# A change to a kernel

A Trainium2 kernel in Tile for eight cores. Each change is traced through the code before it is run; then its result is given, and at the end why.

## The inputs

From the reference program:

~~~python
D_MODEL = 1024
BATCH = 1
SEQ = 512
DEPTH = 1
DEC_BATCH = 1
DEC_SEQ = 256
PAST_LEN = 128
HEAD_DIM = 64
N_HEADS_A = 8
N_HEADS_B = 4
N_HEADS_TOTAL = N_HEADS_A + N_HEADS_B
DILATED_BRANCHES = ((128, 1), (512, 4), (2048, 16))
A_WIDTH = N_HEADS_A * HEAD_DIM
B_QK_WIDTH = N_HEADS_B * 2 * HEAD_DIM
B_V_WIDTH = N_HEADS_B * 2 * HEAD_DIM
IN_WIDTH = 3 * A_WIDTH + 2 * B_QK_WIDTH + B_V_WIDTH
MIX_WIDTH = A_WIDTH + B_V_WIDTH
NUM_BUCKETS = 32
MAX_DISTANCE = 1024
Q_BLOCK = 128
N_KEYS = 128
N_EXPERTS = N_KEYS * N_KEYS
PEER_HEADS = 8
D_KEY = 256
D_KEY_HALF = D_KEY // 2
PEER_TOPK = 16
TOKEN_CHUNK = 128
NORM_EPS = 1e-6
NEG_INF = -1e30
ATTN_SCALE = HEAD_DIM ** -0.5
kernel_name = 'hymba_dilated_diff_peer_encoder'
_drawn_inputs = setup_float32
def setup_float32(seed: int = 0) -> dict:
    key = jax.random.key(0)
    ks = jax.random.split(key, 20)
    f32 = jnp.float32
    def gain(k, shape):
        return 1.0 + 0.01 * jax.random.normal(k, shape, f32)
    return {
        'x_prompt': jax.random.normal(ks[0], (BATCH, SEQ, D_MODEL), f32),
        'x_sample': jax.random.normal(ks[1], (DEC_BATCH, DEC_SEQ, D_MODEL), f32),
        'rel_bias': 0.1 * jax.random.normal(ks[2], (NUM_BUCKETS, N_HEADS_TOTAL), f32),
        'attn_norm_g': gain(ks[3], (DEPTH, D_MODEL)),
        'w_in': jax.random.normal(ks[4], (DEPTH, D_MODEL, IN_WIDTH), f32) * D_MODEL ** -0.5,
        'q_norm_a': gain(ks[5], (DEPTH, HEAD_DIM)),
        'k_norm_a': gain(ks[6], (DEPTH, HEAD_DIM)),
        'q_norm_b': gain(ks[7], (DEPTH, HEAD_DIM)),
        'k_norm_b': gain(ks[8], (DEPTH, HEAD_DIM)),
        'lambda_q1': 0.1 * jax.random.normal(ks[9], (DEPTH, HEAD_DIM), f32),
        'lambda_k1': 0.1 * jax.random.normal(ks[10], (DEPTH, HEAD_DIM), f32),
        'lambda_q2': 0.1 * jax.random.normal(ks[11], (DEPTH, HEAD_DIM), f32),
        'lambda_k2': 0.1 * jax.random.normal(ks[12], (DEPTH, HEAD_DIM), f32),
        'diff_norm_g': gain(ks[13], (DEPTH, 2 * HEAD_DIM)),
        'w_out': jax.random.normal(ks[14], (DEPTH, MIX_WIDTH, D_MODEL), f32) * MIX_WIDTH ** -0.5,
        'ffn_norm_g': gain(ks[15], (DEPTH, D_MODEL)),
        'peer_w_q': jax.random.normal(ks[16], (DEPTH, D_MODEL, PEER_HEADS * D_KEY), f32) * D_MODEL ** -0.5,
        'peer_sub_keys': jax.random.normal(ks[17], (DEPTH, 2, N_KEYS, D_KEY_HALF), f32) * D_KEY_HALF ** -0.5,
        'peer_u': jax.random.normal(ks[18], (DEPTH, N_EXPERTS, D_MODEL), f32) * D_MODEL ** -0.5,
        'peer_v': jax.random.normal(ks[19], (DEPTH, N_EXPERTS, D_MODEL), f32) * D_MODEL ** -0.5,
    }
def setup_float32(seed=0):
    import zlib
    import numpy as np
    out = dict(_drawn_inputs(seed))
    spreads = {}
    factors = {'attn_norm_g': 6.214,
     'q_norm_a': 8.0,
     'k_norm_a': 8.0,
     'q_norm_b': 8.0,
     'k_norm_b': 8.0,
     'lambda_q1': 7.3,
     'lambda_k1': 8.0,
     'diff_norm_g': 8.0,
     'ffn_norm_g': 8.0,
     'peer_w_q': 4.334,
     'peer_sub_keys': 4.288,
     'peer_u': 4.779,
     'peer_v': 4.278,
     'lambda_q2': 8.0,
     'lambda_k2': 8.0}
    for name, (base, spread) in spreads.items():
        noise = np.random.default_rng([zlib.crc32(name.encode()), seed]).standard_normal(out[name].shape)
        drawn = base * np.exp(spread * noise) if base else spread * noise
        out[name] = __import__('jax').numpy.asarray(drawn.astype(out[name].dtype))
    for name, factor in factors.items():
        out[name] = (out[name] * factor).astype(out[name].dtype)
    return out
def setup_inputs():
    return {k: jnp.asarray(v).astype(jnp.bfloat16) for k, v in setup_float32(0).items()}
~~~

## The kernel

This version passes the check below.

~~~python
import math
import numpy as np
import ml_dtypes
import concourse.bass as bass
from concourse import mybir
F32 = mybir.dt.float32
BF = mybir.dt.bfloat16
HF = mybir.dt.float16
I32 = mybir.dt.int32
ACT = mybir.ActivationFunctionType
ALU = mybir.AluOpType
AX = mybir.AxisListType
GROUPS = [list(range(8))]
NEG = -3.0e38
def input_shard_spec():
    return {}
def _bucket(d):
    n = np.abs(d)
    large = 8 + (
        np.log(np.maximum(n, 1).astype(np.float32) / np.float32(8))
        / np.float32(math.log(1024 / 8)) * np.float32(8)
    ).astype(np.int32)
    large = np.minimum(large, 15)
    return (d > 0).astype(np.int32) * 16 + np.where(n < 8, n, large)
def _consts():
    d = 512 - np.arange(1024)
    onehot = np.zeros((34, 1024), np.float32)
    onehot[_bucket(d), np.arange(1024)] = -1.0
    a = np.abs(d)
    cnt = (a <= 64) * 1.0 + ((d % 4 == 0) & (a <= 256)) + (d % 16 == 0)
    logc = np.where(cnt > 0, -np.log(np.maximum(cnt, 1)), 1e30).astype(np.float32)
    onehot[32] = logc.astype(ml_dtypes.bfloat16).astype(np.float32)
    onehot[33] = np.where(cnt > 0, logc - onehot[32], 0.0)
    ident = np.eye(128, dtype=np.float32)
    bf = ml_dtypes.bfloat16
    return onehot.astype(bf), ident.astype(bf)
ET = mybir.EngineType
def _bc(ap, shape):
    return ap.to_broadcast(list(shape))
def kernel(tc, ins, outs):
    nc = tc.nc
    V, S, G, T, Y = nc.vector, nc.scalar, nc.gpsimd, nc.tensor, nc.sync
    c_oh, c_id = _consts()
    d_oh = nc.inline_tensor(c_oh, name="c_oh")
    d_id = nc.inline_tensor(c_id, name="c_id")
    tv_d = nc.dram_tensor("tv_scratch", [2, 1024], F32)
    xs_d = nc.dram_tensor("xs_scratch", [16, 1024], HF)
    pid = nc.sync.partition_id()
    from contextlib import ExitStack
    es = ExitStack()
    P = es.enter_context(tc.tile_pool(name="pers", bufs=1))
    psm = es.enter_context(tc.psum_pool(name="psm", bufs=4))
    pst = es.enter_context(tc.psum_pool(name="pst", bufs=2))
    psa = es.enter_context(tc.psum_pool(name="psa", bufs=1))
    qs = ExitStack()
    W = qs.enter_context(tc.tile_pool(name="wqp", bufs=1, side="right"))
    w_q = W.tile([128, 8, 2048], BF, name="w_q")
    w_out = W.tile([128, 8, 1024], BF, name="w_out")
    ident = P.tile([128, 128], BF, name="ident")
    uT = P.tile([128, 16, 8, 128], BF, name="uT")
    XA = P.tile([128, 8, 768], HF, name="XA")
    ident16 = P.tile([128, 128], HF, name="ident16")
    early = ExitStack()
    E = early.enter_context(tc.tile_pool(name="early", bufs=1))
    E2 = early.enter_context(tc.tile_pool(name="early2", bufs=3))
    xs = ExitStack()
    EX = xs.enter_context(tc.tile_pool(name="xw", bufs=1, side="right"))
    EX2 = xs.enter_context(tc.tile_pool(name="xw2", bufs=2, side="right"))
    KT = (E.tile([128, 4, 4, 128], BF, name="KTp"), E.tile([128, 2, 4, 128], BF, name="KTs"))
    QT = (E.tile([128, 2, 4, 128], BF, name="QTp"), E.tile([128, 2, 2, 128], BF, name="QTs"))
    VV = E.tile([128, 6, 192], HF, name="VV")
    O = E.tile([128, 6, 192], F32, name="O")
    ALL = tc.manual_schedule(engines={ET.PE, ET.Activation, ET.DVE, ET.Pool, ET.SP})
    ALL.__enter__()
    uTf = uT[:].rearrange("p n k t -> p (n k t)")
    x_sb = uTf[:, 0:6144].rearrange("p (b c) -> p b c", b=6)
    w_raw = uTf[:, 6144:9728].rearrange("p (k c) -> p k c", k=8)
    junk = uTf[:, 10240:11264]
    x_own = uTf[0:96, 11264:12288]
    xT = XA[:].rearrange("p r m -> p (r m)").bitcast(BF).rearrange("p (b k t) -> p b k t", b=6, k=8)
    w_hi = EX.tile([128, 8, 256], BF, name="w_hi")
    w_lo = EX.tile([128, 8, 256], BF, name="w_lo")
    w_v = EX.tile([128, 8, 192], HF, name="w_v")
    tv = O[0:2].rearrange("p b c -> p (b c)")[:, 0:1024]
    oh = KT[1][0:34].rearrange("p a b t -> p (a b t)")[:, 0:1024]
    w3 = ins["w_in"][0].rearrange("(k p) c -> p k c", p=128)
    g8 = EX.tile([8, 128], BF, name="g8")
    rb = EX.tile([34, 2], BF, name="rb")
    g8b = EX.tile([8, 128], BF, name="g8b")
    gnb = EX.tile([128, 4, 64], BF, name="gnb")
    lam4 = EX.tile([96, 4, 64], BF, name="lam4")
    dgb = EX.tile([96, 128], BF, name="dgb")
    keys = EX.tile([128, 2, 128], BF, name="keys")
    def xload(blk):
        nme, r0 = ("x_prompt", blk * 128) if blk < 4 else ("x_sample", (blk - 4) * 128)
        Y.dma_start(out=x_sb[:, blk, :], in_=ins[nme][0, r0:r0 + 128, :])
    order = (0, 1, 2, 3, 4, 5)
    S.dma_start(out=ident[:], in_=d_id[:, :])
    S.dma_start(out=x_sb[:, order[0], :], in_=ins["x_prompt"][0, 0:128, :])
    S.dma_start(out=g8[:], in_=ins["attn_norm_g"][0].rearrange("(k p) -> k p", p=128))
    for (dst, base) in ((0, 0), (64, 512), (128, 1536), (192, 2048)):
        Y.dma_start(out=w_raw[:, :, dst:dst + 64], in_=w3[:, :, bass.ds(pid * 64 + base, 64)])
    xload(order[1])
    Y.dma_start(out=w_raw[:, :, 256:320], in_=w3[:, :, bass.ds(pid * 64 + 1024, 64)])
    Y.dma_start(out=w_raw[:, :, 320:448], in_=w3[:, :, bass.ds((pid // 2) * 128 + 2560, 128)])
    Y.dma_start(out=oh, in_=d_oh[:, :])
    Y.dma_start(out=rb[0:32, 0:1], in_=ins["rel_bias"][:, bass.ds(pid, 1)])
    Y.dma_start(out=rb[0:32, 1:2], in_=ins["rel_bias"][:, bass.ds((pid // 2) + 8, 1)])
    for i, nme in enumerate(("q_norm_a", "q_norm_b", "k_norm_a", "k_norm_b")):
        Y.dma_start(out=gnb[:, i, :], in_=ins[nme][0:1, :].partition_broadcast(128))
    for blk in order[2:]:
        xload(blk)
    Y.dma_start(out=g8b[:], in_=ins["ffn_norm_g"][0].rearrange("(k p) -> k p", p=128))
    Y.dma_start(out=x_own[0:64, :], in_=ins["x_prompt"][0, bass.ds(pid * 64, 64), :])
    Y.dma_start(out=x_own[64:96, :], in_=ins["x_sample"][0, bass.ds(pid * 32, 32), :])
    Y.dma_start(out=keys[:], in_=ins["peer_sub_keys"][0].rearrange("z n k -> n z k"))
    for i, nme in enumerate(("lambda_q1", "lambda_k1", "lambda_q2", "lambda_k2")):
        Y.dma_start(out=lam4[:, i, :], in_=ins[nme][0:1, :].partition_broadcast(96))
    Y.dma_start(out=dgb[:], in_=ins["diff_norm_g"][0:1, :].partition_broadcast(96))
    cneg = P.tile([128, 8], F32, name="cneg")
    G.memset(cneg[:], -0.5)
    G.memset(rb[32:34, 0:1], 1.0)
    G.memset(rb[32:34, 1:2], 0.0)
    iota_i = P.tile([128, 128], I32, name="iota_i")
    G.iota(iota_i[:], pattern=[[1, 128]], base=0, channel_multiplier=0)
    ones = P.tile([128, 128], F32, name="ones")
    G.memset(ones[:], 1.0)
    iota_f = EX.tile([128, 128], F32, name="iota_f")
    G.tensor_copy(out=iota_f[:], in_=iota_i[:])
    iota_r = P.tile([128, 128, 16], BF, name="iota_r")
    gT = E.tile([128, 16], F32, name="gT")
    def gtrans(src, c0):
        pg = pst.tile([128, 8], BF, name="tp")
        T.transpose(pg[:], src[:], ident[0:8, 0:8])
        V.tensor_copy(out=gT[:, c0:c0 + 8], in_=pg[:])
    def evac32(out, in_):
        V.tensor_scalar(out=out, in0=in_, scalar1=0, scalar2=None, op0=ALU.bitwise_or)
    ssx = E.tile([128, 6], F32, name="ssx")
    rsx = E.tile([128, 6], F32, name="rsx")
    epx = E.tile([128, 6], F32, name="epx")
    msx = E.tile([128, 6], F32, name="msx")
    xp = {}
    def xtrans(blk):
        pt = xp[blk] = pst.tile([128, 8, 128], BF, name="tp")
        for k in range(8):
            T.transpose(pt[:, k, :], x_sb[:, blk, k * 128:(k + 1) * 128], ident[:])
    def xevac(blk):
        evac32(xT[:, blk].rearrange("p k t -> p (k t)").bitcast(I32),
               xp[blk][:].rearrange("p k t -> p (k t)").bitcast(I32))
    def xstat(blk):
        S.activation(junk, x_sb[:, blk, :], ACT.Square, accum_out=ssx[:, blk:blk + 1])
        b = slice(blk, blk + 1)
        G.tensor_scalar(out=msx[:, b], in0=ssx[:, b], scalar1=1.0 / 1024, scalar2=1e-6, op0=ALU.mult, op1=ALU.add)
        G.tensor_scalar(out=epx[:, b], in0=msx[:, b], scalar1=1e-6, scalar2=None, op0=ALU.mult)
        G.tensor_tensor(out=rsx[:, b], in0=msx[:, b], in1=cneg[:, 0:1], op=ALU.pow)
    def rsqrt0(out, x):
        y = out.bitcast(I32)
        V.tensor_scalar(out=y, in0=x.bitcast(I32), scalar1=1, scalar2=None, op0=ALU.logical_shift_right)
        V.tensor_scalar(out=y, in0=y, scalar1=-1, scalar2=1597463007, op0=ALU.mult, op1=ALU.add)
    def newton(out, y0, x, shape):
        t = E2.tile(shape, F32, name="rs_t", bufs=1)
        for y in (y0, out):
            V.tensor_tensor(out=t[:], in0=y, in1=y, op=ALU.mult)
            V.scalar_tensor_tensor(out=t[:], in0=t[:], scalar=-0.5, in1=x, op0=ALU.mult, op1=ALU.mult)
            V.scalar_tensor_tensor(out=out, in0=t[:], scalar=1.5, in1=y, op0=ALU.add, op1=ALU.mult)
    gnf = EX.tile([128, 4, 64], F32, name="gnf")
    gg = EX.tile([128, 4, 64], F32, name="gg")
    pj, rqs, qks, tmps = {}, {}, {}, {}
    pv = {}
    def proj_qk(blk, k0=0, k1=8):
        if k0 == 0:
            pj[blk] = psm.tile([128, 256], F32, name="mm")
        for k in range(k0, k1):
            T.matmul(pj[blk][:], xT[:, blk, k, :], w_hi[:, k, :], start=(k == 0), stop=False)
            T.matmul(pj[blk][:], xT[:, blk, k, :], w_lo[:, k, :], start=False, stop=(k == 7))
    def proj_v(blk):
        pv[blk] = psm.tile([128, 192], F32, name="mm")
        for k in range(8):
            T.matmul(pv[blk][:], xT[:, blk, k, :], w_v[:, k, :], start=(k == 0), stop=(k == 7))
    def post_q1(blk):
        ps4 = pj[blk][:, 0:256].rearrange("p (g c) -> p g c", g=4)
        sq = EX2.tile([128, 4, 64], F32, name="sq")
        S.activation(sq[:], ps4, ACT.Square)
        ss = EX2.tile([128, 4], F32, name="ss")
        V.tensor_reduce(out=ss[:], in_=sq[:], axis=AX.X, op=ALU.add)
        s2 = EX2.tile([128, 4], F32, name="s2")
        G.tensor_scalar(out=s2[:], in0=ss[:], scalar1=1.0 / 64, scalar2=epx[:, blk:blk + 1], op0=ALU.mult, op1=ALU.add)
        rqs[blk] = EX2.tile([128, 4], F32, name="rq")
        G.tensor_tensor(out=rqs[blk][:], in0=s2[:], in1=cneg[:, 0:4], op=ALU.pow)
        tmps[blk] = EX2.tile([128, 4, 64], F32, name="qf")
        V.tensor_tensor(out=tmps[blk][:], in0=ps4, in1=gg[:], op=ALU.mult)
    def post_v(blk):
        S.activation(VV[:, blk, :], pv[blk][:], ACT.Copy, scale=rsx[:, blk:blk + 1])
    def post_q2(blk):
        qf = tmps[blk]
        V.tensor_tensor(out=qf[:], in0=qf[:], in1=_bc(rqs[blk][:].unsqueeze(2), [128, 4, 64]), op=ALU.mult)
        qf4 = qf[:].rearrange("p (a t) c -> p a t c", a=2)
        qk = qks[blk] = EX2.tile([128, 2, 6, 64], BF, name="qk")
        S.copy(out=qk[:, :, 0:4:2, :], in_=qf4)
        V.tensor_tensor(out=qk[:, :, 1:5:3, :], in0=qf4, in1=qk[:, :, 0:4:2, :], op=ALU.subtract)
        G.tensor_copy(out=qk[:, :, 3:6:2, :], in_=qk[:, :, 2:5:2, :])
    qp = {}
    def qktrans(blk):
        pt = qp[blk] = pst.tile([128, 6, 128], BF, name="tp")
        qkf = qks[blk][:].rearrange("p a s c -> p (a s c)")
        for s in range(6):
            T.transpose(pt[:, s, :], qkf[:, s * 128:(s + 1) * 128], ident[:])
    def qkevac(blk):
        pti = qp[blk][:].bitcast(I32)
        q, kb = (0, blk) if blk < 4 else (1, blk - 4)
        evac32(KT[q][:, kb].rearrange("p (a t) c -> p a t c", a=2).bitcast(I32),
               pti.rearrange("p (a t) c -> p a t c", a=2)[:, :, 1:3, :])
        ns, nb = (2, 4) if q == 0 else (4, 2)
        for a in range(2):
            evac32(QT[q][:, a].bitcast(I32).rearrange("p b (s j) -> p s b j", j=8)[:, ns * kb:ns * kb + ns],
                   pti[:, 3 * a, :].rearrange("p (s b j) -> p s b j", s=ns, b=nb))
    nlam = E.tile([96, 1], F32, name="nlam")
    dg = E.tile([96, 128], F32, name="dg")
    keysT = P.tile([128, 2, 128], BF, name="keysT")
    xoT = E.tile([128, 8, 96], BF, name="xoT")
    def consts1():
        lp = EX.tile([96, 2, 64], F32, name="lp")
        V.tensor_tensor(out=lp[:], in0=lam4[:, 0:4:2, :], in1=lam4[:, 1:4:2, :], op=ALU.mult)
        ls = EX.tile([96, 2], F32, name="ls")
        V.tensor_reduce(out=ls[:], in_=lp[:], axis=AX.X, op=ALU.add)
        le = EX.tile([96, 2], F32, name="le")
        S.activation(le[:], ls[:], ACT.Exp)
        V.scalar_tensor_tensor(out=nlam[:], in0=le[:, 1:2], scalar=-0.2, in1=le[:, 0:1], op0=ALU.add, op1=ALU.subtract)
        G.tensor_scalar(out=dg[:], in0=dgb[:], scalar1=0.8, scalar2=None, op0=ALU.mult)
    def consts2():
        gtrans(g8b, 8)
        pk = pst.tile([128, 2, 128], BF, name="tp")
        for z in range(2):
            T.transpose(pk[:, z, :], keys[:, z, :], ident[:])
        evac32(keysT[:].bitcast(I32), pk[:].bitcast(I32))
        po_ = pst.tile([128, 8, 96], BF, name="tp")
        for k in range(8):
            T.transpose(po_[:, k, :], x_own[:, k * 128:(k + 1) * 128], ident[0:96, 0:96])
        evac32(xoT[:].bitcast(I32), po_[:].bitcast(I32))
    tp_p = E.tile([128, 2, 560], F32, name="tp_p")
    tp_s = E.tile([128, 2, 272], F32, name="tp_s")
    NU = 6
    def toep(tile, a, n, o0, ln):
        v = tile[:, a, n - 1 - o0:n - o0]
        return bass.AP(v.tensor, v.offset, [list(v.ap[0]), [-1, ln]])
    units = [(0, u // 2, u % 2) for u in range(7)] + [(1, 0, 0), (0, 3, 1), (1, 0, 1), (1, 1, 0), (1, 1, 1)]
    SEQ = ((0, 512, 4, tp_p, 560), (512, 256, 2, tp_s, 272))
    st = {}
    def at_s(u):
        seq, b, a = units[u]
        t0, ln, nb, tpt, nT = SEQ[seq]
        qT = QT[seq][:, a, b, :]
        ps = psm.tile([128, 512], F32, name="mm")
        T.matmul(ps[:, 0:ln], qT, KT[seq][:, :, 2 * a, :], start=True, stop=False)
        T.matmul(ps[:, 0:ln], qT, KT[seq][:, :, 2 * a + 1, :], start=False, stop=True)
        sc = E2.tile([128, 512], F32, name="sc")
        mn = E2.tile([128, 1], F32, name="mn")
        o0 = (nb - 1 - b) * 16
        V.tensor_tensor_reduce(out=sc[:, 0:ln], in0=ps[:, 0:ln], in1=toep(tpt, a, nT, o0, ln), scale=1.0,
                               scalar=-NEG, op0=ALU.add, op1=ALU.min, accum_out=mn[:])
        pe = E2.tile([128, 512], HF, name="pe")
        z = E2.tile([128, 1], F32, name="z", bufs=4)
        S.activation(pe[:, 0:ln], sc[:, 0:ln], ACT.Exp, bias=mn[:], scale=-1.0, accum_out=z[:])
        st[u] = [pe, z]
    def at_t(u):
        seq, b, a = units[u]
        ln = SEQ[seq][1]
        pe, z = st[u]
        nk = ln // 128
        pt = pst.tile([128, 4, 128], HF, name="tp")
        for k in range(nk):
            T.transpose(pt[:, k, :], pe[:, k * 128:(k + 1) * 128], ident16[:])
        pT = E2.tile([128, 4, 128], HF, name="pT")
        evac32(pT[:, 0:nk, :].bitcast(I32), pt[:, 0:nk, :].bitcast(I32))
        rz = E2.tile([128, 1], F32, name="rz")
        V.reciprocal(out=rz[:], in_=z[:])
        st[u] = [pT, rz]
    def at_v(u):
        seq, b, a = units[u]
        t0, ln = SEQ[seq][0:2]
        nk = ln // 128
        pT, rz = st[u]
        w = 128 if a else 64
        c0 = 64 if a else 0
        po = psa.tile([128, 128], F32, name=f"y{u % 2}")
        for k in range(nk):
            T.matmul(po[:, 0:w], pT[:, k, :], VV[:, t0 // 128 + k, c0:c0 + w], start=(k == 0), stop=(k == nk - 1))
        S.activation(O[:, seq * 4 + b, c0:c0 + w], po[:, 0:w], ACT.Copy, scale=rz[:])
    un = {}
    def uload(n):
        un[n] = E2.tile([128, 1024], BF, name="un", bufs=NU)
        Y.dma_start(out=un[n][:], in_=ins["peer_u"][0, bass.ds(pid * 2048 + n * 128, 128), :])
    def utrans(n, on_dve, pool=None):
        pt = (pool or pst).tile([128, 8, 128], BF, name="mm" if pool else "tp")
        for k in range(8):
            T.transpose(pt[:, k, :], un[n][:, k * 128:(k + 1) * 128], ident[:])
        if on_dve:
            evac32(uT[:, n].rearrange("p k t -> p (k t)").bitcast(I32), pt[:].rearrange("p k t -> p (k t)").bitcast(I32))
        else:
            S.copy(out=uT[:, n], in_=pt[:])
        if n + NU < 16:
            uload(n + NU)
    def wprep(k):
        if k in (2, 5):
            G.tensor_scalar(out=w_hi[:, k, :], in0=w_raw[:, k, 0:256], scalar1=gT[:, k:k + 1], scalar2=None, op0=ALU.mult)
        else:
            S.activation(w_hi[:, k, :], w_raw[:, k, 0:256], ACT.Copy, scale=gT[:, k:k + 1])
        V.scalar_tensor_tensor(out=w_lo[:, k, :], in0=w_raw[:, k, 0:256], scalar=gT[:, k:k + 1],
                               in1=w_hi[:, k, :], op0=ALU.mult, op1=ALU.subtract)
    def vprep():
        for k in range(8):
            if k % 2:
                S.activation(w_v[:, k, :], w_raw[:, k, 256:448], ACT.Copy, scale=gT[:, k:k + 1])
            else:
                V.tensor_scalar(out=w_v[:, k, :], in0=w_raw[:, k, 256:448], scalar1=gT[:, k:k + 1], scalar2=None,
                                op0=ALU.mult)
    o = order
    zero = EX.tile([128, 256], BF, name="zero")
    V.memset(zero[:], 0.0)
    def warm_pe(n):
        pz = psm.tile([128, 256], F32, name="mm")
        for _ in range(n):
            T.matmul(pz[:], zero[:, 0:128], zero[:], start=True, stop=True)
    warm_pe(13)
    gtrans(g8, 0)
    G.tensor_copy(out=ident16[:], in_=ident[:])
    xtrans(o[0])
    xevac(o[0])
    warm_pe(13)
    xstat(o[0])
    G.memset(gg[:], 1.0)
    for k in range(4):
        wprep(k)
    proj_qk(o[0], 0, 4)
    xtrans(o[1])
    for k in range(4, 8):
        wprep(k)
    proj_qk(o[0], 4, 8)
    xevac(o[1])
    G.tensor_copy(out=gnf[:], in_=gnb[:])
    G.tensor_tensor(out=gg[:, 1:4:2, :], in0=gnf[:, 0:2, :], in1=gnf[:, 2:4, :], op=ALU.mult)
    G.tensor_scalar(out=gg[:, 1:4:2, :], in0=gg[:, 1:4:2, :], scalar1=-0.125, scalar2=None, op0=ALU.mult)
    vprep()
    post_q1(o[0])
    proj_qk(o[1])
    xstat(o[1])
    for h in range(2):
        pb = psa.tile([2, 512], F32, name=f"y{h}")
        T.matmul(pb[:], rb[:], oh[:, h * 512:(h + 1) * 512], start=True, stop=True)
        if h:
            V.tensor_copy(out=tv[:, 512:1024], in_=pb[:])
        else:
            S.copy(out=tv[:, 0:512], in_=pb[:])
    Y.dma_start(out=tv_d[:, :], in_=tv)
    for (tile, n, st_, x0) in ((tp_p, 560, 64, 1), (tp_s, 272, 32, 257)):
        for s_ in range(8):
            src = bass.AP(tv_d, x0 + st_ * s_, [[1, 16], [1024, 2], [1, n]])
            Y.dma_start(out=tile[16 * s_:16 * s_ + 16, :, :], in_=src)
    for n in range(NU):
        uload(n)
    for k in range(0, 8, 4):
        Y.dma_start(out=w_out[:, k:k + 4, :],
                    in_=ins["w_out"][0, k * 128:(k + 4) * 128, :].rearrange("(k p) c -> p k c", p=128))
    for k in range(8):
        Y.dma_start(out=w_q[:, k, :], in_=ins["peer_w_q"][0, k * 128:(k + 1) * 128, :])
    proj_v(o[0])
    post_q2(o[0])
    xtrans(o[2])
    post_v(o[0])
    xevac(o[2])
    post_q1(o[1])
    xstat(o[2])
    proj_v(o[1])
    qktrans(o[0])
    qkevac(o[0])
    def step(t):
        if t < 12:
            at_s(t)
        if 0 <= t - 2 < 12:
            at_t(t - 2)
        if 0 <= t - 3 < 12:
            at_v(t - 3)
    for i in range(2, 6):
        b, prev = o[i], o[i - 1]
        post_q2(prev)
        post_v(prev)
        proj_qk(b)
        if i < 5:
            xtrans(o[i + 1])
            xevac(o[i + 1])
        post_q1(b)
        if i < 5:
            xstat(o[i + 1])
        if i == 5:
            step(2)
        qktrans(prev)
        qkevac(prev)
        if i == 5:
            step(3)
            post_q2(b)
        proj_v(b)
        if i == 2:
            consts2()
        if i == 3:
            consts1()
        if i == 4:
            step(0)
            step(1)
        if i == 5:
            step(4)
    post_v(o[5])
    qktrans(o[5])
    step(5)
    qkevac(o[5])
    step(6)
    G.tensor_copy(out=iota_r[:], in_=_bc(iota_f[:].unsqueeze(2), [128, 128, 16]))
    xs.close()
    ms = ExitStack()
    EM = ms.enter_context(tc.tile_pool(name="mid", bufs=1, side="right", reuse_waits="tile"))
    for t in range(7, 12 + 3):
        step(t)
        if t == 11:
            utrans(0, False, psm)
        if t == 13:
            utrans(1, True, psm)
    OR = EM.tile([96, 8, 192], F32, name="OR")
    with tc.collective(replica_groups=GROUPS, shared_outs=[OR[0:64], OR[64:96]], sems=2) as cc:
        incs = [cc.remote_dma_broadcast_einops(OR[16 * b0:16 * b1], O[:, b0:b1, :], remote_sem=cc.sems[i],
                                               rearrange="R (S j) b c -> S (b j) R c", sizes={"S": 8, "j": 16})
                for i, (b0, b1) in enumerate(((0, 4), (4, 6)))]
        cc.wait_inc(cc.sems[0], incs[0], acquire=[OR[0:64]])
        cc.wait_inc(cc.sems[1], incs[1], acquire=[OR[64:96]])
    utrans(2, True)
    utrans(3, False)
    utrans(4, True, psm)
    ohi = [EM.tile([96, 512], HF, name=f"ohi{i}") for i in range(2)]
    ob = EM.tile([96, 4, 128], F32, name="ob")
    S.copy(out=ohi[0][:].rearrange("p (h c) -> p h c", h=8), in_=OR[:, :, 0:64])
    V.scalar_tensor_tensor(out=ob[:], in0=OR[:, 1:8:2, 64:192], scalar=nlam[:], in1=OR[:, 0:8:2, 64:192],
                           op0=ALU.mult, op1=ALU.add)
    oTs = [EM.tile([128, 4, 96], HF, name=f"oT{i}") for i in range(2)]
    def otrans(half):
        pt = psm.tile([128, 4, 96], HF, name="mm")
        for k in range(4):
            T.transpose(pt[:, k, :], ohi[half][:, k * 128:(k + 1) * 128], ident16[0:96, 0:96])
        evac32(oTs[half][:].bitcast(I32), pt[:].bitcast(I32))
    otrans(0)
    obj = E.tile([96, 128], F32, name="obj")
    obt = E.tile([96, 4], F32, name="obt")
    for h in range(4):
        V.tensor_tensor_reduce(out=obj[:], in0=ob[:, h, :], in1=ob[:, h, :], scale=1.0 / 128, scalar=1e-6,
                               op0=ALU.mult, op1=ALU.add, accum_out=obt[:, h:h + 1])
    utrans(5, False)
    obr = E.tile([96, 4], F32, name="obr")
    G.tensor_tensor(out=obr[:], in0=obt[:], in1=cneg[0:96, 0:4], op=ALU.pow)
    px = [psm.tile([128, 4, 96], F32, name="mm") for _ in range(2)]
    def x1mm(h, k0, k1):
        if k0 == 0:
            T.matmul(px[h][:], ident[:], xoT[:, 4 * h:4 * h + 4, :], start=True, stop=False)
        for d4 in range(4):
            d = 4 * h + d4
            for k in range(k0, k1):
                T.matmul(px[h][:, d4, :], w_out[:, k, d * 128:(d + 1) * 128], oTs[k // 4][:, k % 4, :], start=False,
                         stop=(k == 7 and d4 == 3))
    x1mm(0, 0, 4)
    x1mm(1, 0, 4)
    ohB = ohi[1][:].rearrange("p (h c) -> p h c", h=4)
    obd = EM.tile([96, 4, 128], F32, name="obd")
    V.tensor_tensor(out=obd[:], in0=ob[:], in1=_bc(dg[:].unsqueeze(1), [96, 4, 128]), op=ALU.mult)
    for h in range(4):
        if h % 2:
            S.activation(ohB[:, h, :], obd[:, h, :], ACT.Copy, scale=obr[:, h:h + 1])
        else:
            V.tensor_scalar(out=ohB[:, h, :], in0=obd[:, h, :], scalar1=obr[:, h:h + 1], scalar2=None, op0=ALU.mult)
    utrans(6, False)
    utrans(7, False)
    otrans(1)
    x1mm(0, 4, 8)
    x1mm(1, 4, 8)
    x1T = EM.tile([128, 8, 96], F32, name="x1T")
    x1g = EM.tile([128, 8, 96], F32, name="x1g")
    sqT = EM.tile([128, 8, 96], F32, name="sqT")
    sqs = EM.tile([128, 2, 96], F32, name="sqs")
    for h in range(2):
        S.activation(sqT[:, 4 * h:4 * h + 4, :], px[h][:], ACT.Square)
    for h in range(2):
        V.tensor_reduce(out=sqs[:, h, :], in_=sqT[:, 4 * h:4 * h + 4, :].rearrange("p k i -> p i k"), axis=AX.X,
                        op=ALU.add)
    for h in range(2):
        V.tensor_tensor(out=x1g[:, 4 * h:4 * h + 4, :], in0=px[h][:],
                        in1=_bc(gT[:, 8 + 4 * h:12 + 4 * h].unsqueeze(2), [128, 4, 96]), op=ALU.mult)
    for n in range(8, 12):
        utrans(n, False)
    for h in range(2):
        S.copy(out=x1T[:, 4 * h:4 * h + 4, :], in_=px[h][:])
    pn = psm.tile([128, 96], F32, name="mm")
    for h in range(2):
        T.matmul(pn[:], ones[:], sqs[:, h, :], start=(h == 0), stop=(h == 1))
    pn1 = psm.tile([96, 1], F32, name="mm")
    for h in range(2):
        T.matmul(pn1[:], sqs[:, h, :], ones[:, 0:1], start=(h == 0), stop=(h == 1))
    for n in range(12, 15):
        utrans(n, False)
    msT = EM.tile([128, 96], F32, name="msT")
    V.tensor_scalar(out=msT[:], in0=pn[:], scalar1=1.0 / 1024, scalar2=1e-6, op0=ALU.mult, op1=ALU.add)
    rs0 = EM.tile([128, 96], F32, name="rs0")
    rsqrt0(rs0[:], msT[:])
    XQ = [P.tile([128, 4, 96], HF, name=f"XQ{h}") for h in range(2)]
    for h in range(2):
        V.tensor_tensor(out=XQ[h][:], in0=x1g[:, 4 * h:4 * h + 4, :], in1=_bc(rs0[:].unsqueeze(1), [128, 4, 96]), op=ALU.mult)
    rsT = EM.tile([128, 96], F32, name="rsT")
    newton(rsT[:], rs0[:], msT[:], [128, 96])
    XN = P.tile([128, 8, 80], HF, name="XN")
    XAf = XA[:].rearrange("p r m -> p (r m)")
    XAh = [XAf[:, h * 2560:(h + 1) * 2560].rearrange("p (r m) -> p r m", r=8) for h in range(2)]
    with tc.collective(replica_groups=GROUPS, shared_outs=XAh, sems=2) as cc:
        for h in range(2):
            hs = slice(4 * h, 4 * h + 4)
            V.tensor_tensor(out=XN[:, hs], in0=x1g[:, hs, 0:80], in1=_bc(rsT[:, 0:80].unsqueeze(1), [128, 4, 80]),
                            op=ALU.mult)
            inc = cc.remote_dma_broadcast_einops(XAh[h], XN[:, hs].rearrange("p k i -> p (k i)"),
                                                 remote_sem=cc.sems[h], repeat="R p m -> S p R m")
        for h in range(2):
            cc.wait_inc(cc.sems[h], inc, acquire=[XAh[h]])
    XNs = EM.tile([128, 8, 16], HF, name="XNs")
    V.tensor_tensor(out=XNs[:], in0=x1g[:, :, 80:96], in1=_bc(rsT[:, 80:96].unsqueeze(1), [128, 8, 16]), op=ALU.mult)
    mst = EM.tile([96, 1], F32, name="mst")
    V.tensor_scalar(out=mst[:], in0=pn1[:], scalar1=1.0 / 1024, scalar2=1e-6, op0=ALU.mult, op1=ALU.add)
    rt0 = EM.tile([96, 1], F32, name="rt0")
    rsqrt0(rt0[:], mst[:])
    V.tensor_tensor(out=mst[:], in0=mst[:], in1=rt0[:], op=ALU.mult)
    V.tensor_tensor(out=mst[:], in0=mst[:], in1=rt0[:], op=ALU.mult)
    rst = P.tile([96, 1], F32, name="rst")
    G.tensor_tensor(out=rst[:], in0=mst[:], in1=cneg[0:96, 0:1], op=ALU.pow)
    X1P = P.tile([128, 2, 5, 16, 8], BF, name="X1P")
    x1v = x1T[:, :, 0:80].rearrange("p h (b j) -> p b j h", j=16)
    G.tensor_copy(out=X1P[:, 0], in_=x1v)
    G.tensor_tensor(out=X1P[:, 1], in0=x1v, in1=X1P[:, 0], op=ALU.subtract)
    x1s = P.tile([128, 8, 16], F32, name="x1s")
    G.tensor_copy(out=x1s[:], in_=x1T[:, :, 80:96])
    SP = EM.tile([96, 16, 128], F32, name="SP")
    M = P.tile([96, 8, 2, 16], F32, name="M")
    qg = {}
    def qmm(grp):
        pq = psm.tile([128, 4, 96], F32, name="mm")
        for i in range(4):
            pz = grp * 4 + i
            for k in range(8):
                T.matmul(pq[:, i, :], w_q[:, k, pz * 128:(pz + 1) * 128], XQ[k // 4][:, k % 4, :], start=(k == 0), stop=(k == 7))
        qg[grp] = EM.tile([128, 4, 96], HF, name=f"qh{grp % 2}")
        S.copy(out=qg[grp][:], in_=pq[:])
    def qscore(grp):
        pss = psm.tile([96, 4, 128], F32, name="mm")
        for i in range(4):
            T.matmul(pss[:, i, :], qg[grp][:, i, :], keysT[:, i % 2, :], start=True, stop=True)
        V.scalar_tensor_tensor(out=SP[:, grp * 4:grp * 4 + 4, :].bitcast(I32), in0=pss[:].bitcast(I32), scalar=-128,
                               in1=_bc(iota_i[0:96, :].unsqueeze(1), [96, 4, 128]),
                               op0=ALU.bitwise_and, op1=ALU.bitwise_or)
    def top16(rows, wks, fill):
        for (m, r), wk in zip(rows, wks):
            V.max(out=m[:, 0:8], in_=r)
        for (m, r), wk in zip(rows, wks):
            V.match_replace(out=wk[:], in_to_replace=m[:, 0:8], in_values=r, imm_value=fill)
        for (m, r), wk in zip(rows, wks):
            V.max(out=m[:, 8:16], in_=wk[:])
    wks = [EM.tile([96, 128], F32, name=f"wk{i}") for i in range(4)]
    def qtop(grp):
        top16([(M[:, pz // 2, pz % 2, :], SP[:, pz, :]) for pz in range(grp * 4, grp * 4 + 4)], wks, NEG)
    qmm(0)
    qmm(1)
    qscore(0)
    qmm(2)
    qtop(0)
    qscore(1)
    qmm(3)
    pxn = pst.tile([16, 8, 128], HF, name="tp")
    for k in range(8):
        T.transpose(pxn[:, k, :], XNs[:, k, :], ident16[:])
    qtop(1)
    qscore(2)
    utrans(15, False)
    warm = EM.tile([1, 8], F32, name="warm")
    S.activation(warm[:], cneg[0:1, :], ACT.Gelu)
    xr = EM.tile([16, 1024], HF, name="xr")
    S.copy(out=xr[:], in_=pxn[:].rearrange("t k d -> t (k d)"))
    Y.dma_start(out=xs_d[:, :], in_=xr[:])
    qtop(2)
    qscore(3)
    qtop(3)
    early.close()
    late = ExitStack()
    L = late.enter_context(tc.tile_pool(name="late", bufs=1, reuse_waits="tile"))
    L2 = late.enter_context(tc.tile_pool(name="late2", bufs=2, reuse_waits="tile"))
    ms.close()
    tk = ExitStack()
    TK = tk.enter_context(tc.tile_pool(name="topk", bufs=1, side="right", reuse_waits="tile"))
    NB, NX = 2, 3
    xb = {}
    def xbload(i):
        xb[i] = L2.tile([128, NB, 1024], HF, name="xb", bufs=NX)
        Y.dma_start(out=xb[i][:], in_=xs_d[i * NB:(i + 1) * NB, :].partition_broadcast(128))
    for i in range(NX):
        xbload(i)
    v_sb = L.tile([128, 16, 1024], BF, name="v_sb")
    def vload(n):
        G.tensor_copy(out=v_sb[0:1, n:n + 4, 0:1], in_=XA[0:1, 0, 0:4].unsqueeze(2))
        Y.dma_start(out=v_sb[:, n:n + 4, :],
                    in_=ins["peer_v"][0, bass.ds(pid * 2048 + n * 128, 512), :].rearrange("(n p) d -> p n d", p=128))
    for n in range(0, 16, 4):
        vload(n)
    A = L.tile([128, 16, 640], BF, name="A")
    XA5 = [a.rearrange("p r (k b j) -> p k b r j", k=4, b=5) for a in XAh]
    def ustage(n):
        for b0, nb in ((0, 3), (3, 2)):
            ps = psm.tile([128, 384], F32, name="mm")
            for k in range(8):
                T.matmul(ps[:, 0:nb * 128].rearrange("p (b r j) -> p b r j", b=nb, r=8), uT[:, n, k, :],
                         XA5[k // 4][:, k % 4, b0:b0 + nb], start=(k == 0), stop=(k == 7))
            S.activation(A[:, n, b0 * 128:(b0 + nb) * 128], ps[:, 0:nb * 128], ACT.Gelu)
    for n in range(4):
        ustage(n)
    IDX = TK.tile([96, 8, 2, 16], I32, name="IDX")
    V.tensor_scalar(out=IDX[:], in0=M[:].bitcast(I32), scalar1=127, scalar2=None, op0=ALU.bitwise_and)
    MS = TK.tile([96, 8, 2, 16], F32, name="MS")
    V.tensor_scalar(out=MS[:], in0=M[:], scalar1=rst[:], scalar2=None, op0=ALU.mult)
    EF = TK.tile([96, 8, 2, 16], F32, name="EF")
    V.tensor_copy(out=EF[:], in_=IDX[:])
    V.tensor_scalar(out=EF[:, :, 0, :], in0=EF[:, :, 0, :], scalar1=128.0, scalar2=None, op0=ALU.mult)
    cand = TK.tile([96, 8, 50], F32, name="cand")
    ec = TK.tile([96, 8, 50], F32, name="ec")
    segs, off = [], 0
    for i in range(5):
        n = 16 // (i + 1)
        segs.append((off, i, 1, n))
        off += n
    segs.append((off, 5, 3, 2))
    segs.append((off + 6, 8, 8, 1))
    for (eng, dst, src) in ((V, cand, MS), (G, ec, EF)):
        for (o, i, ni, n) in segs:
            shp = [96, 8, ni, n]
            eng.tensor_tensor(out=dst[:, :, o:o + ni * n].rearrange("p h (i j) -> p h i j", i=ni),
                              in0=_bc(src[:, :, 0, i:i + ni].unsqueeze(3), shp),
                              in1=_bc(src[:, :, 1, 0:n].unsqueeze(2), shp), op=ALU.add)
    CM = TK.tile([96, 8, 16], F32, name="CM")
    wk2 = [TK.tile([96, 50], F32, name=f"wk2{i}") for i in range(4)]
    for p in range(0, 8, 4):
        top16([(CM[:, q, :], cand[:, q, :]) for q in range(p, p + 4)], wk2, NEG)
    w1 = TK.tile([96, 8, 50], F32, name="w1")
    mk = TK.tile([96, 8, 50], F32, name="mk")
    sh = [96, 8, 50]
    V.tensor_tensor(out=w1[:], in0=cand[:], in1=_bc(CM[:, :, 0:1], sh), op=ALU.subtract)
    S.activation(w1[:], w1[:], ACT.Exp)
    V.tensor_tensor(out=mk[:], in0=cand[:], in1=_bc(CM[:, :, 15:16], sh), op=ALU.is_ge)
    V.tensor_tensor(out=w1[:], in0=w1[:], in1=mk[:], op=ALU.mult)
    zz = TK.tile([96, 8], F32, name="zz")
    V.tensor_reduce(out=zz[:], in_=w1[:], axis=AX.X, op=ALU.add)
    V.reciprocal(out=zz[:], in_=zz[:])
    V.tensor_scalar(out=zz[:], in0=zz[:], scalar1=0.499, scalar2=None, op0=ALU.mult)
    V.tensor_tensor(out=w1[:], in0=w1[:], in1=_bc(zz[:].unsqueeze(2), sh), op=ALU.mult)
    V.tensor_tensor(out=ec[:], in0=ec[:], in1=mk[:], op=ALU.mult)
    V.tensor_tensor(out=w1[:], in0=w1[:], in1=ec[:], op=ALU.add)
    K16 = TK.tile([96, 8, 16], F32, name="K16")
    for p in range(0, 8, 4):
        top16([(K16[:, q, :], w1[:, q, :]) for q in range(p, p + 4)], wk2, -1.0)
    kf = K16[:].rearrange("p h k -> p (h k)")
    ei = TK.tile([96, 128], I32, name="ei")
    V.tensor_copy(out=ei[:], in_=kf)
    ef = TK.tile([96, 128], F32, name="ef")
    V.tensor_copy(out=ef[:], in_=ei[:])
    dec = TK.tile([96, 3, 128], BF, name="dec")
    V.tensor_tensor(out=ef[:], in0=kf, in1=ef[:], op=ALU.subtract)
    V.tensor_scalar(out=dec[:, 2, :], in0=ef[:], scalar1=1.0 / 0.499, scalar2=None, op0=ALU.mult)
    i12 = TK.tile([96, 2, 128], I32, name="i12")
    V.tensor_scalar(out=i12[:, 0, :], in0=ei[:], scalar1=7, scalar2=None, op0=ALU.logical_shift_right)
    V.tensor_scalar(out=i12[:, 1, :], in0=ei[:], scalar1=127, scalar2=None, op0=ALU.bitwise_and)
    V.tensor_copy(out=dec[:, 0:2, :], in_=i12[:])
    for n in range(4, 9):
        ustage(n)
    pd = pst.tile([128, 3, 96], BF, name="tp")
    for i in range(3):
        T.transpose(pd[:, i, :], dec[:, i, :], ident[0:96, 0:96])
    dT = L.tile([128, 3, 96], BF, name="dT")
    V.tensor_copy(out=dT[:], in_=pd[:])
    ixf = L.tile([128, 16], F32, name="ixf")
    V.scalar_tensor_tensor(out=ixf[:], in0=dT[:, 0, 80:96], scalar=128.0, in1=dT[:, 1, 80:96], op0=ALU.mult, op1=ALU.add)
    eidx = L.tile([128, 16], I32, name="eidx")
    V.tensor_copy(out=eidx[:], in_=ixf[:])
    tk.close()
    qs.close()
    R0 = late.enter_context(tc.tile_pool(name="ga", bufs=1, side="right", reuse_waits="tile"))
    RG = late.enter_context(tc.tile_pool(name="ug", bufs=6, side="right", reuse_waits="tile"))
    RP = late.enter_context(tc.tile_pool(name="udp", bufs=2, side="right", reuse_waits="tile"))
    ohs = ExitStack()
    R2 = ohs.enter_context(tc.tile_pool(name="oneh", bufs=2, side="right", reuse_waits="tile"))
    GA = [R0.tile([128, 8, 256], BF, name=f"GA{b}") for b in range(5)]
    av = L.tile([128, 16], F32, name="av")
    wv = L.tile([128, 16], HF, name="wv")
    ug = {}
    VG = uT[:].rearrange("p n k t -> p n (k t)")
    def ugather(t):
        ug[t] = RG.tile([128, 1024], BF, name="ug")
        G.indirect_dma_start(out=ug[t][:], out_offset=None, in_=ins["peer_u"][0],
                             in_offset=bass.IndirectOffsetOnAxis(ap=eidx[:, t:t + 1], axis=0))
    def vgather(t):
        G.indirect_dma_start(out=VG[:, t % 16, :], out_offset=None, in_=ins["peer_v"][0],
                             in_offset=bass.IndirectOffsetOnAxis(ap=eidx[:, t:t + 1], axis=0))
    def udot(t):
        pr = RP.tile([128, 1024], HF, name="pr")
        x = xb[t // NB][:, t % NB, :]
        if t % 2:
            V.tensor_tensor(out=pr[:], in0=ug[t][:], in1=x, op=ALU.mult)
            S.activation(pr[:], pr[:], ACT.Copy, accum_out=av[:, t:t + 1])
        else:
            V.tensor_tensor_reduce(out=pr[:], in0=ug[t][:], in1=x, scale=1.0, scalar=0.0,
                                   op0=ALU.mult, op1=ALU.add, accum_out=av[:, t:t + 1])
        if t % NB == NB - 1 and t // NB + NX < 16 // NB:
            xbload(t // NB + NX)
    def vweights(t0, n):
        ga = RP.tile([128, 16], F32, name="ga")
        S.activation(ga[:, 0:n], av[:, t0:t0 + n], ACT.Gelu)
        V.tensor_tensor(out=wv[:, t0:t0 + n], in0=ga[:, 0:n], in1=dT[:, 2, 80 + t0:80 + t0 + n], op=ALU.mult)
    ohv = {}
    def onehots(b):
        sh3 = [128, 128, 16]
        o1 = R2.tile(sh3, BF, name="o1")
        o2 = R2.tile(sh3, BF, name="o2")
        bs = slice(16 * b, 16 * b + 16)
        V.tensor_tensor(out=o2[:], in0=iota_r[:], in1=_bc(dT[:, 1, bs].unsqueeze(1), sh3), op=ALU.is_equal)
        V.tensor_tensor(out=o2[:], in0=o2[:], in1=_bc(dT[:, 2, bs].unsqueeze(1), sh3), op=ALU.mult)
        V.tensor_tensor(out=o1[:], in0=iota_r[:], in1=_bc(dT[:, 0, bs].unsqueeze(1), sh3), op=ALU.is_equal)
        ohv[b] = (o1, o2)
    def gates(b):
        o1, o2 = ohv[b]
        Gs = R2.tile([128, 128, 16], BF, name="Gs")
        for t4 in range(4):
            pgm = psm.tile([128, 4, 128], F32, name="mm")
            for i in range(4):
                t = t4 * 4 + i
                T.matmul(pgm[:, i, :], o2[:, :, t], o1[:, :, t], start=True, stop=True)
            S.copy(out=Gs[:, :, t4 * 4:t4 * 4 + 4], in_=pgm[:].rearrange("p t n -> p n t"))
        with tc.collective(replica_groups=GROUPS, shared_outs=[GA[b][:]], sems=1) as cc:
            inc = cc.remote_dma_broadcast_einops(GA[b][:], Gs[:].rearrange("p n j -> p (n j)"), remote_sem=cc.sems[0],
                                                 rearrange="R p (S m) -> S p R m", sizes={"S": 8})
            cc.wait_inc(cc.sems[0], inc, acquire=[GA[b][:]])
    for t in range(6):
        ugather(t)
    onehots(0)
    onehots(1)
    ustage(9)
    ustage(10)
    gates(0)
    vgather(0)
    vgather(1)
    ustage(11)
    onehots(2)
    gates(1)
    vgather(2)
    vgather(3)
    ustage(12)
    onehots(3)
    gates(2)
    ustage(13)
    onehots(4)
    gates(3)
    ustage(14)
    gates(4)
    for t in range(4, 13):
        vgather(t)
    ustage(15)
    A6 = A[:].rearrange("p n (b r j) -> p b n r j", b=5, r=8)
    ohs.close()
    F = late.enter_context(tc.tile_pool(name="fin", bufs=1, side="right", reuse_waits="tile"))
    XR = F.tile([128, 4, 128], F32, name="XR")
    F2 = late.enter_context(tc.tile_pool(name="fin2", bufs=2, side="right", reuse_waits="tile"))
    for b0, nb in ((0, 4),):
        pxr = psa.tile([128, 512], F32, name="y0")
        for b in range(nb):
            for hl in range(2):
                T.matmul(pxr[:, b * 128:(b + 1) * 128], X1P[:, hl, b0 + b].rearrange("p j h -> p (j h)"), ident[:],
                         start=(hl == 0), stop=(hl == 1))
        S.copy(out=XR[:, b0:b0 + nb].rearrange("p b m -> p (b m)"), in_=pxr[:, 0:nb * 128])
    Hs, Pbs, PRs = {}, {}, {}
    def hmul(b, n0=0, n1=16):
        if n0 == 0:
            Hs[b] = F2.tile([128, 16, 128], BF, name="H")
        V.tensor_tensor(out=Hs[b][:, n0:n1].rearrange("p n (r j) -> p n r j", r=8), in0=A6[:, b, n0:n1],
                        in1=GA[b][:].rearrange("p r (n j) -> p n r j", n=16)[:, n0:n1], op=ALU.mult)
    def vmm(b, h):
        if h == 0:
            Pbs[b] = F2.tile([128, 1024], BF, name="Pb")
        if b == 4 and h:
            for c0 in (512, 768):
                ps = psm.tile([128, 256], F32, name="mm")
                for n in range(16):
                    T.matmul(ps[:], Hs[b][:, n, :], v_sb[:, n, c0:c0 + 256], start=(n == 0), stop=(n == 15))
                S.copy(out=Pbs[b][:, c0:c0 + 256], in_=ps[:])
            return
        ps = psm.tile([128, 512], F32, name="mm")
        for n in range(16):
            T.matmul(ps[:], Hs[b][:, n, :], v_sb[:, n, h * 512:(h + 1) * 512], start=(n == 0), stop=(n == 15))
        S.copy(out=Pbs[b][:, h * 512:(h + 1) * 512], in_=ps[:])
    def exchange(b):
        pat, kw = "R (S j) (h m) -> S (j h) R m", {"S": 8, "h": 8}
        PRs[b] = F2.tile([128, 8, 128], BF, name="PR")
        with tc.collective(replica_groups=GROUPS, shared_outs=[PRs[b][:]], sems=1) as cc:
            inc = cc.remote_dma_broadcast_einops(PRs[b][:], Pbs[b][:], remote_sem=cc.sems[0], rearrange=pat, sizes=kw)
            cc.wait_inc(cc.sems[0], inc, acquire=[PRs[b][:]])
    def reduce_block(b):
        yo = F2.tile([128, 128], BF, name="yo")
        if b < 4:
            ysum = F2.tile([128, 128], F32, name="ysum")
            V.tensor_reduce(out=ysum[:], in_=PRs[b][:].rearrange("p r m -> p m r"), axis=AX.X, op=ALU.add)
            V.tensor_tensor(out=yo[:], in0=ysum[:], in1=XR[:, b, :], op=ALU.add)
        else:
            py = psa.tile([128, 128], F32, name="y0")
            for hl in range(2):
                T.matmul(py[:], X1P[:, hl, b].rearrange("p j h -> p (j h)"), ident[:], start=(hl == 0), stop=False)
            for r in range(8):
                T.matmul(py[:], ident[:], PRs[b][:, r, :], start=False, stop=(r == 7))
            V.tensor_copy(out=yo[:], in_=py[:])
        YA = F2.tile([128, 1024], BF, name="YA")
        with tc.collective(replica_groups=GROUPS, shared_outs=[YA[:]], sems=1) as cc:
            inc = cc.remote_dma_broadcast_einops(YA[:], yo[:], remote_sem=cc.sems[0],
                                                 repeat="R (j h) m -> S (R j) (h m)", sizes={"h": 8})
            cc.wait_inc(cc.sems[0], inc, acquire=[YA[:]])
        dp = outs[0][0].rearrange("(r b j) d -> b r j d", r=8, b=4)
        ds = outs[1][0].rearrange("(r b j) d -> b r j d", r=8, b=2)
        Y.dma_start(out=dp[b] if b < 4 else ds[b - 4], in_=YA[:])
    ysp = psa.tile([128, 8, 16], F32, name="y1")
    def vsparse(t):
        for k in range(8):
            T.matmul(ysp[:, k, t:t + 1], VG[:, t % 16, k * 128:(k + 1) * 128], wv[:, t:t + 1], start=True, stop=True)
    def store_sparse():
        yb = F.tile([128, 8, 16], BF, name="yb")
        V.tensor_tensor(out=yb[:], in0=ysp[:], in1=x1s[:], op=ALU.add)
        ys = F.tile([16, 1024], BF, name="ys")
        for h in range(2):
            pt = pst.tile([16, 4, 128], BF, name="tp")
            for k in range(4):
                T.transpose(pt[:, k, :], yb[:, 4 * h + k, :], ident[:])
            (S.copy if h else V.tensor_copy)(out=ys[:, h * 512:(h + 1) * 512], in_=pt[:].rearrange("t k d -> t (k d)"))
        YS = F.tile([64, 8, 256], BF, name="YS")
        with tc.collective(replica_groups=GROUPS, shared_outs=[YS[:]], sems=1) as cc:
            inc = cc.remote_dma_broadcast_einops(YS[:], ys[:], remote_sem=cc.sems[0],
                                                 repeat="R p (h m) -> S (p h) R m", sizes={"h": 4})
            cc.wait_inc(cc.sems[0], inc, acquire=[YS[:]])
        Y.dma_start(out=outs[1][0].rearrange("(r b j) (h m) -> b (j h) r m", r=8, b=2, h=4)[1], in_=YS[:])
    def udots(t0, t1):
        for t in range(t0, t1):
            udot(t)
            if t + 6 < 16:
                ugather(t + 6)
    hmul(0, 0, 8)
    udots(0, 4)
    for t in range(13, 16):
        vgather(t)
    hmul(0, 8, 14)
    hmul(0, 14, 16)
    for b in range(5):
        vmm(b, 0)
        if b < 4:
            hmul(b + 1)
        if b < 3:
            udots(4 + 4 * b, 8 + 4 * b)
        if b == 2:
            vweights(0, 16)
        if b:
            reduce_block(b - 1)
        if b == 4:
            for t in range(8):
                vsparse(t)
        vmm(b, 1)
        exchange(b)
    for t in range(8, 16):
        vsparse(t)
    store_sparse()
    reduce_block(4)
    ALL.__exit__(None, None, None)
    late.close()
    es.close()
~~~

## The check

Each version is built for the chip and then run in the instruction-level simulator with its race detector on. The run must end, and the outputs must be finite and agree with the reference within bounds. A version can fail by a data race, a semaphore race, a deadlock, NaN or inf, wrong values, a read of memory that it has not written, or a refusal by the build. The simulator fills memory that was never written with NaN and refuses most reads of bytes that still belong to an earlier tile. Tile gives a tile its slot at its first write; tiles of one tag take their slots in the order in which the code first writes them, while other ready work may be reordered; a deadlock over slots is found when the kernel is built. The race detector takes semaphore waits and drains, with what follows from them, as order. Queue order serves between TensorE's matmuls and transposes, except in the row-tile case below; on another engine it does not order a compute instruction's write after an earlier compute instruction's read, whatever the distance. It also counts as data races, when nothing orders them, two engines on one PSUM bank and 32-partition quadrant, reads included; two matmuls from different row tiles of one tiling mode into one bank and quadrant; and two Pool instructions in which different Q7 cores both read or both write the same 16 partitions, the cores being counted from each operand's start partition. A wait on an engine's compute instruction covers its earlier compute instructions. Most reads of SBUF or PSUM bytes last written under another tensor's name are refused, padding included.

## Change 1, to the kernel above

~~~diff
--- before.py
+++ after.py
@@ -473,8 +473,8 @@
         else:
             V.tensor_scalar(out=ohB[:, h, :], in0=obd[:, h, :], scalar1=obr[:, h:h + 1], scalar2=None, op0=ALU.mult)
     utrans(6, False)
-    utrans(7, False)
     otrans(1)
+    utrans(7, True)
     x1mm(0, 4, 8)
     x1mm(1, 4, 8)
     x1T = EM.tile([128, 8, 96], F32, name="x1T")
@@ -489,17 +489,15 @@
     for h in range(2):
         V.tensor_tensor(out=x1g[:, 4 * h:4 * h + 4, :], in0=px[h][:],
                         in1=_bc(gT[:, 8 + 4 * h:12 + 4 * h].unsqueeze(2), [128, 4, 96]), op=ALU.mult)
-    for n in range(8, 12):
+    for n in range(8, 10):
         utrans(n, False)
-    for h in range(2):
-        S.copy(out=x1T[:, 4 * h:4 * h + 4, :], in_=px[h][:])
     pn = psm.tile([128, 96], F32, name="mm")
     for h in range(2):
         T.matmul(pn[:], ones[:], sqs[:, h, :], start=(h == 0), stop=(h == 1))
     pn1 = psm.tile([96, 1], F32, name="mm")
     for h in range(2):
         T.matmul(pn1[:], sqs[:, h, :], ones[:, 0:1], start=(h == 0), stop=(h == 1))
-    for n in range(12, 15):
+    for n in range(10, 12):
         utrans(n, False)
     msT = EM.tile([128, 96], F32, name="msT")
     V.tensor_scalar(out=msT[:], in0=pn[:], scalar1=1.0 / 1024, scalar2=1e-6, op0=ALU.mult, op1=ALU.add)
@@ -567,11 +565,16 @@
     def qtop(grp):
         top16([(M[:, pz // 2, pz % 2, :], SP[:, pz, :]) for pz in range(grp * 4, grp * 4 + 4)], wks, NEG)
     qmm(0)
+    for h in range(2):
+        S.copy(out=x1T[:, 4 * h:4 * h + 4, :], in_=px[h][:])
+    utrans(12, False)
     qmm(1)
     qscore(0)
     qmm(2)
     qtop(0)
     qscore(1)
+    utrans(13, False)
+    utrans(14, False)
     qmm(3)
     pxn = pst.tile([16, 8, 128], HF, name="tp")
     for k in range(8):
~~~

### Trace

1. Hunks in order.
 - Hunk 1: `utrans(7, ...)` moves from before `otrans(1)` to after it, and its evacuation moves from ScalarE to VectorE; it touches `pst` tag "tp", `un[7]` and `uT[:, 7]`.
 - Hunk 2: `utrans` 8 and 9 stay. The two `S.copy(out=x1T..., in_=px[h][:])` leave. `utrans` 10 and 11 now follow `pn`/`pn1`; 12 to 14 leave.
 - Hunk 3: the two `x1T` copies and `utrans(12, False)` arrive after `qmm(0)`; `utrans` 13 and 14 arrive after `qscore(1)`.

2. Hunk 1. With `on_dve` true, `evac32` runs a VectorE bitwise_or on int32 views of `pt` and of `uT[:, 7]`. The output is SBUF, the single tensor input is PSUM, and utrans(4) has the same shapes and types: [128, 512] int32 on each side. `n + NU` = 13, so `uload(13)` is still issued after utrans(7). Its slot is that of `un[7]`, and the transposes that read `un[7]` come first. The tag order stays 7, 8, 9. Legal.

3. Do the `un` loads keep up with the moved transposes? There are six slots. utrans(8) loads 14, utrans(9) loads 15, and utrans(10) onward load nothing. `un[12]`, `un[13]` and `un[14]` therefore have their loads issued by utrans 6, 7 and 8, before the new positions. `uT[:, 12:15]` is first read in `ustage(12)` and later, well after. Each tile is written by its own utrans ahead of that. Nothing breaks here.

4. Does the longer life of `px` lock `psm`? Four slots exist under "mm". `px[0]` and `px[1]` hold two until the moved copies. The tiles between are the `otrans(1)` tile, `pn`, `pn1` and the `pq` of `qmm(0)`. The first is evacuated by VectorE before `x1mm(0, 4, 8)`; `pn` is read by `msT` and `pn1` by `mst`, both written before `qmm(0)`. With slots drawn from the free ones, two remain: otrans in c, pn in d, pn1 in c, pq in d after `msT`. `qmm(0)`'s own `S.copy` precedes the `x1T` copies, and those free `px` before `qmm(1)`. No cycle shows under free-slot allocation; a strictly rotating allocation would put `pn1` behind `px[0]`, and the lines printed do not call for one.

5. Who reads `x1T`, and where? Before the change its only writers are the two copies in the `x1g` section. The readers follow the XN collective:
 - `x1v = x1T[:, :, 0:80].rearrange(...)`
 - `G.tensor_copy(out=X1P[:, 0], in_=x1v)`
 - `G.tensor_tensor(out=X1P[:, 1], in0=x1v, in1=X1P[:, 0], op=ALU.subtract)`
 - `G.tensor_copy(out=x1s[:], in_=x1T[:, :, 80:96])`

 Are any of these moved? Hunk 2 removes 17 lines and leaves 15, and hunk 3 starts at 567 before and 565 after. The offset of -2 is constant, so no other line between them moves. These three GpSimd instructions remain ahead of `SP = EM.tile(...)`, of `def qmm`, and so of `qmm(0)`.

6. The order is then: three GpSimd reads of `x1T`, `qmm(0)`, and only then the first write of `x1T` for h = 0 (k 0..3) and h = 1 (k 4..7). Could dependency tracking place the writes first? Dependencies follow the order of the code: a later write is held behind an earlier read as write-after-read. The copy cannot supply the value. All 8 x 96 columns lack any earlier write, under this name or by aliasing, since `x1T` is its own `EM` tile. The slot too is given at the first write, so at these reads the tile has none of its own data.

7. Consequence further on: `X1P` would feed `XR` and block 4's `py`, and `x1s` feeds `yb`, so the residual part of every output would be spoiled. The reads themselves come earlier than that. `sqT` and `x1g` read `px` directly and are unaffected.

8. Remaining place: `utrans` 13 and 14 take "tp" slots before `pxn`, whose evacuations are ScalarE copies in order. Closed.

9. Forecast: the reads of `x1T` precede its only writes on every schedule, so the first failure is a read of never-written memory. A build-time complaint or slot cycle over a tile read before its first write is the lesser alternative; NaN downstream would come later.

Verdict before the run: it reads memory that it has not written, or goes out of bounds (chance of passing: 3 in 100).

### Result

The version read memory that it had not written, or went out of bounds.

~~~text
concourse.bass_interp.WorkerFailure: Worker process crashed during simulation: 1 (exit code 1), 5 (exit code 1), 6 (exit code 1)
Worker 1 raised RuntimeError: Attempt to read data for sbuf tensor x1T_1212 (id: 182) accessed memory that's potentially conflicting with
- sq_628 (line 182, id: 80)
- ss_630 (line 184, id: 81)
- s2_632 (line 186, id: 82)
~~~

## Trying a fix

Step 5 finds it, and step 6 orders it: the Pool reads precede both writes of `x1T`. The message's `x1T_1212` (id 182) is that tile; its bytes still belong to `sq_628`, `ss_630` and `s2_632` (ids 80 to 82), at lines 182, 184 and 186. The three reads must follow the moved copies.

~~~diff
--- before.py
+++ after.py
@@ -533,8 +533,5 @@
     X1P = P.tile([128, 2, 5, 16, 8], BF, name="X1P")
     x1v = x1T[:, :, 0:80].rearrange("p h (b j) -> p b j h", j=16)
-    G.tensor_copy(out=X1P[:, 0], in_=x1v)
-    G.tensor_tensor(out=X1P[:, 1], in0=x1v, in1=X1P[:, 0], op=ALU.subtract)
     x1s = P.tile([128, 8, 16], F32, name="x1s")
-    G.tensor_copy(out=x1s[:], in_=x1T[:, :, 80:96])
     SP = EM.tile([96, 16, 128], F32, name="SP")
     M = P.tile([96, 8, 2, 16], F32, name="M")
@@ -568,4 +565,7 @@
     for h in range(2):
         S.copy(out=x1T[:, 4 * h:4 * h + 4, :], in_=px[h][:])
+    G.tensor_copy(out=X1P[:, 0], in_=x1v)
+    G.tensor_tensor(out=X1P[:, 1], in0=x1v, in1=X1P[:, 0], op=ALU.subtract)
+    G.tensor_copy(out=x1s[:], in_=x1T[:, :, 80:96])
     utrans(12, False)
     qmm(1)
~~~

Both copies now write all 8 x 96 columns before the Pool reads, and `X1P` and `x1s` are first used long after, in the final stage. The reads stay before `ms.close()`, so the reuse of `x1T` waits for them. No tile is added. The version already reached simulation, so holding `px` over `qmm(0)` built without a slot deadlock. A fault hidden by the early stop is the remaining risk, and a small one. Chance of passing: 92 in 100.

The patched version passed the check.

The patched version passed; it was not run on a chip. The patch cures the fault: the three reads take what the copies wrote, and the change stays whole. It adds no order beyond that dependence, and gives up only the Pool reads' place ahead of `qmm(0)`. The two copies could instead stand just before the reads, still after `pn` and `pn1`, at the price of their new place behind `qmm(0)`.

## Why change 1 failed

Dependencies follow code order: a write placed after a read is held behind it and cannot supply it. The check states the rule broken, a read of bytes that still belong to an earlier tile. Before the change both `px` copies stood ahead of the three reads. A chip would be harmed too: the code gives the `X1P` and `x1s` residual terms stale bytes, with no `px` data in them.

The trace in hindsight. The forecast was right. Steps 5 and 6 decided it: the readers precede the only writes, and the -2 offset (565 against 567) agrees with the diff, which shows no line between them moved.

Step 5 is false in "Hunk 2 removes 17 lines and leaves 15": the hunk spans 17 lines before and 15 after, with four lines removed and two added. The offset of -2 and the conclusion stand.

Step 4 left rotation of the `psm` slots open and step 9 a build complaint. The message is from simulation, so the build ended. The patched version keeps the `px` copies after `qmm(0)`, past `pn` and `pn1`, and passes, so the longer life of `px` locks no slots.

To carry over. When a write is moved later in a Tile kernel, or a read earlier, list every reader that needs what the write puts in the tile and check that each still comes after it in code order, since a write placed after a read cannot supply it.
